# A change to a kernel

A Trainium2 kernel in Tile. Each change is traced through the code before it is run; then its result is given, and at the end why.

## The inputs

From the reference program:

~~~python
D_MODEL = 1024
BATCH = 1
SEQ = 1024
DEPTH = 1
GRID_W = 64
CTX_LEN = 256
D_BRANCH = D_MODEL // 2
NA_HEAD_DIM = 64
NA_HEADS = D_BRANCH // NA_HEAD_DIM
WIN_ROWS = 8
WIN_COLS = 16
Q_COLS = 16
BAND_COLS = min(Q_COLS + WIN_COLS, GRID_W)
SHORT_CONV_W = 3
CONF_CONV_W = 31
N_BRANCH = 3
EPS = 1e-6
NEG_INF = -1e30
A_Q = 0 * D_BRANCH
A_K = 1 * D_BRANCH
A_V = 2 * D_BRANCH
A_Z = 3 * D_BRANCH
B_B = 4 * D_BRANCH
B_C = 5 * D_BRANCH
B_V = 6 * D_BRANCH
B_Z = 7 * D_BRANCH
C_GLU = 8 * D_BRANCH
C_Z = 10 * D_BRANCH
GATES = 11 * D_BRANCH
D_IN = GATES + N_BRANCH * D_MODEL
kernel_name = 'hybrid_na_shortconv_conformer_dit'
_drawn_inputs = setup_inputs
def setup_inputs(seed: int = 0) -> dict:
    key = jax.random.key(seed)
    ks = jax.random.split(key, 20)
    def nrm(k, shape, scale):
        return jax.random.normal(k, shape, jnp.float32) * scale
    return {
        'x': nrm(ks[0], (BATCH, SEQ, D_MODEL), 1.0),
        'c': nrm(ks[1], (BATCH, D_MODEL), 1.0),
        'ctx': nrm(ks[2], (BATCH, CTX_LEN, D_MODEL), 1.0),
        'c_ctx': nrm(ks[3], (D_MODEL,), 1.0),
        'norm_g': 1.0 + nrm(ks[4], (DEPTH, D_MODEL), 0.05),
        'w_ada': nrm(ks[5], (DEPTH, D_MODEL, 3 * D_MODEL), D_MODEL ** -0.5),
        'b_ada': nrm(ks[6], (DEPTH, 3 * D_MODEL), 0.02),
        'w_in': nrm(ks[7], (DEPTH, D_MODEL, D_IN), D_MODEL ** -0.5),
        'q_norm_g': 1.0 + nrm(ks[8], (DEPTH, NA_HEAD_DIM), 0.05),
        'k_norm_g': 1.0 + nrm(ks[9], (DEPTH, NA_HEAD_DIM), 0.05),
        'rpb': nrm(ks[10], (DEPTH, NA_HEADS, 2 * WIN_ROWS - 1, 2 * WIN_COLS - 1), 0.1),
        'conv_short_w': nrm(ks[11], (DEPTH, SHORT_CONV_W, D_BRANCH), SHORT_CONV_W ** -0.5),
        'conv_conf_w': nrm(ks[12], (DEPTH, CONF_CONV_W, D_BRANCH), CONF_CONV_W ** -0.5),
        'conv_conf_b': nrm(ks[13], (DEPTH, D_BRANCH), 0.02),
        'ln_conf_g': 1.0 + nrm(ks[14], (DEPTH, D_BRANCH), 0.05),
        'ln_conf_b': nrm(ks[15], (DEPTH, D_BRANCH), 0.02),
        'w_out_a': nrm(ks[16], (DEPTH, D_BRANCH, D_MODEL), D_BRANCH ** -0.5),
        'w_out_b': nrm(ks[17], (DEPTH, D_BRANCH, D_MODEL), D_BRANCH ** -0.5),
        'w_out_c': nrm(ks[18], (DEPTH, D_BRANCH, D_MODEL), D_BRANCH ** -0.5),
        'w_o': nrm(ks[19], (DEPTH, D_MODEL, D_MODEL), D_MODEL ** -0.5),
    }
def setup_inputs(seed=0):
    import zlib
    import numpy as np
    out = dict(_drawn_inputs(seed))
    spreads = {}
    factors = {'ctx': 3.369,
     'q_norm_g': 8.0,
     'k_norm_g': 8.0,
     'rpb': 49.503,
     'conv_conf_b': 8.0,
     'ln_conf_g': 7.172,
     'ln_conf_b': 27.228}
    for name, (base, spread) in spreads.items():
        noise = np.random.default_rng([zlib.crc32(name.encode()), seed]).standard_normal(out[name].shape)
        drawn = base * np.exp(spread * noise) if base else spread * noise
        out[name] = __import__('jax').numpy.asarray(drawn.astype(out[name].dtype))
    for name, factor in factors.items():
        out[name] = (out[name] * factor).astype(out[name].dtype)
    return out
~~~

## The kernel

This version passes the check below. Parts that the changes do not touch are left out, as marked.

~~~python
from contextlib import ExitStack
import concourse.bass as bass
import concourse.tile as tile
from concourse import mybir
from concourse._compat import with_exitstack
from concourse.masks import make_identity
F32 = mybir.dt.float32
F32R = mybir.dt.float32r
BF16 = mybir.dt.bfloat16
AF = mybir.ActivationFunctionType
ALU = mybir.AluOpType
AX = mybir.AxisListType
PSUM = bass.MemoryType.PSUM
DRAM = bass.MemoryType.DRAM
P = 128
D = 1024
KT = 8
S = 1024
L = 256
EPS = 1e-6
HD = 64
IMG_W = 48
TYPE_OFF = (0, 288, 672)
MASK_N = 960
QB = 8
SPAN = 384
KINDS = ((TYPE_OFF[1], 3, 0, 0), (TYPE_OFF[0], 2, 0, SPAN), (TYPE_OFF[2] + 96, 2, 1, SPAN + 256))
FIRST_COL = (0, 8, 0)
BIAS_AT = (SPAN, 0, SPAN + 256)
SLOTS = 20
WARM = 10
NT = 2
ROWS = 15
LAG = 3
EARLY = 6
BEHIND = 4
RAW1 = 6
GATED = 6
CTX_AT = (8, 3, 3, 3)
CTX_ROWS = {5: 4, 4: 5, 3: 6, 2: 7, 1: 7, 0: 7}
@with_exitstack
def tile_hybrid(ctx: ExitStack, tc, x, xT, cx, cond, crow, ng, w_ada, b_ada, wqkv, wz,
# ... lines 43 to 45 left out
    cst = ctx.enter_context(tc.tile_pool(name="cst", bufs=1))
    hp_pool = ctx.enter_context(tc.tile_pool(name="hT", bufs=1, reuse_waits="tile"))
    edge = ctx.enter_context(tc.tile_pool(name="edge", bufs=1, side="right"))
    edge.tile([P, 32], F32, name="edge")
    rp = ctx.enter_context(tc.tile_pool(name="rp", bufs=6, side="right"))
    wctx = ExitStack()
    wp = wctx.enter_context(tc.tile_pool(name="w", bufs=9, side="right"))
    dram = ctx.enter_context(tc.tile_pool(name="dram", bufs=1, space=DRAM))
    mctx = ExitStack()
    ps_m = mctx.enter_context(tc.tile_pool(name="ps_m", bufs=2, space=PSUM))
    ps_q = mctx.enter_context(tc.tile_pool(name="ps_q", bufs=1, space=PSUM))
    small = cst.tile([P, 56], F32, name="pad0")
    ident = cst.tile([P, P], F32, name="ident")
    make_identity(nc, ident)
    half_neg = cst.tile([P, 8], F32, name="half_neg")
    pool.memset(half_neg, -0.5)
    def const(src, shape, name):
        t = cst.tile(shape, F32, name=name)
        nc.sync.dma_start(t, src)
        return t
    def rsqrt_mean(dst, ss, n, k):
        pool.tensor_scalar(out=dst, in0=ss, scalar1=1.0 / n, scalar2=EPS, op0=ALU.mult, op1=ALU.add)
        state["pow"] = pool.tensor_tensor(out=dst, in0=dst, in1=half_neg[:, :k], op=ALU.pow)
    def split_chunk(src, n, lo_eng, raw=None):
        wp = state["wp"]
        if raw is None:
            raw = wp.tile([P, 384], F32, tag="wr", name="wr", bufs=3)
            nc.sync.dma_start(raw[:, :n], src)
        hi = wp.tile([P, 384], F32R, tag="wh", name="wh")
        act.copy(hi[:, :n], raw[:, :n])
        lo = wp.tile([P, 384], F32R, tag="wl", name="wl")
        lo_eng.tensor_tensor(out=lo[:, :n], in0=raw[:, :n], in1=hi[:, :n].bitcast(F32), op=ALU.subtract)
        return hi, lo
    def load_w(src, kts, lo_eng):
        parts = []
        for k0 in range(0, kts, 3):
            n = min(3, kts - k0)
            hi, lo = split_chunk(src[:, k0 * P : (k0 + n) * P], n * P, lo_eng)
            for i in range(n):
                parts.append((hi[:, i * P : (i + 1) * P], lo[:, i * P : (i + 1) * P]))
        return parts
    def mm3(ps, terms):
        n = len(terms)
        for i, (ah, al, bh, bl) in enumerate(terms):
            pe.matmul(ps, ah, bh, start=i == 0, stop=False)
            pe.matmul(ps, ah, bl, start=False, stop=False)
            pe.matmul(ps, al, bh, start=False, stop=i == n - 1)
    def qkv_weights(hp):
        return [split_chunk(wqkv[hp, :, k * 384 : (k + 1) * 384], 384, (dve, pool)[k % 2]) for k in range(KT)]
    vd = [dram.tile([S, P], F32, name=f"vd{i}") for i in range(4)]
    yad = [dram.tile([P, S], F32, name=f"yad{i}") for i in range(4)]
    ud = [dram.tile([P, S], F32, name=f"ud{i}") for i in range(4)]
    zad = [dram.tile([P, S], F32, name=f"zad{i}") for i in range(4)]
    zbd = [dram.tile([P, S], F32, name=f"zbd{i}") for i in range(4)]
    ysd = [dram.tile([P, S], F32, name=f"ysd{i}") for i in range(4)]
    zcd = [dram.tile([P, S], F32, name=f"zcd{i}") for i in range(4)]
    cvd = [dram.tile([P, S], F32, name=f"cvd{i}") for i in range(4)]
    gd = [dram.tile([P, S], F32, name=f"gd{i}") for i in range(3 * KT)]
    td = [[dram.tile([P, 512], F32, name=f"td{i}{j}") for j in range(4)] for i in range(4)]
    ZA, BG, CG, BV, BZ, CA, CGL, CZ, GT = 0, 4, 8, 12, 16, 20, 24, 28, 32
# ... lines 106 to 108 left out
    def pairs():
        g = iter(gate_no)
        two_gates = lambda: ("gate", next(g), next(g))
        for i in range(4):
            if i % 2 == 0:
                yield "bz", i, i + 1
            yield "b_start", i, None
            yield two_gates()
            yield "b_end", i, next(g)
        for i in range(4):
            yield ("cz", i, i + 1) if i % 2 == 0 else ("za", i - 1, i)
            yield two_gates()
    plan = list(pairs())
    whole_groups = (0, 10)
    ahead_of = [n for n in range(len(plan)) if n not in whole_groups]
    last_gates = gate_no[20:]
    def lead(n):
        kind, i, _ = plan[n]
        return {"bz": BZ, "b_start": CG, "gate": GT, "b_end": BG, "cz": CZ, "za": ZA}[kind] + i
    state = {"wp": wp}
    qg8 = cst.tile([P, 1], F32, name="qg8")
    kgn = cst.tile([P, 1], F32, name="kgn")
    def qkv(hp, w=None, cts=None, first=(), mid=None):
        w = w or qkv_weights(hp)
        qT = a1.tile([P, QB, P], F32, tag="qT", name="qT")
        kT = a1.tile([P, 8, P], F32, tag="kT", name="kT")
        kcT = a1.tile([P, L], F32, tag="kcT", name="kcT")
        tms = []
        def image(ts):
            for t in ts:
# ... lines 139 to 141 left out
                else:
                    ps = ps_m.tile([P, 512], F32, tag="m", name="ps")
                    mm3(ps[:, :384], [(hcols(0, k, sl), hcols(1, k, sl), w[k][0], w[k][1]) for k in range(KT)])
                tm = a1.tile([P, 256], F32, tag="tm", name="tm", bufs=5)
                raw = a1.tile([P, 384], F32, tag="raw", name="raw", bufs=3)
# ... lines 147 to 150 left out
                if t % 4 == 3:
                    hf = t // 4
                    ps = ps_q.tile([P, 512], F32, tag="q", name="psq")
# ... lines 154 to 157 left out
                    ps = ps_q.tile([P, 512], F32, tag="q", name="psk")
# ... lines 159 to 163 left out
        def values():
            vb = a1.tile([P, 8, P], F32, tag="vb", name="vb")
            vsrc = vd[hp].rearrange("(r j c) d -> j r c d", r=16, j=8, c=8)
            for j in range(8):
                state["vb"] = nc.sync.dma_start(vb[:, j, :], vsrc[j])
            return vb
        def context():
            if not state["vc"]:
                a1.tile([P, 2 * L], F32R, tag="cht", name="cht", bufs=4)
            state["vc"] = 1
            vc = [a1.tile([P, 2, P], F32R, tag=f"vc{h}", name="vc") for h in range(2)]
            pc = [ps_m.tile([P, 512], F32, tag="m", name="psc"), ps_q.tile([P, 512], F32, tag="q", name="psc")]
            for k in range(KT):
                if cts:
                    cht = cts[k // 2][:, k % 2]
                else:
                    cht = a1.tile([P, 2 * L], F32R, tag="cht", name="cht", bufs=4)
# ... lines 181 to 188 left out
            pst_ = ps_q.tile([P, 512], F32, tag="q", name="pskc")
            raws = []
            for t in range(2):
                tm = a1.tile([P, 256], F32, tag="tm", name="tmc", bufs=5)
                raw = a1.tile([P, 384], F32, tag="raw", name="rawc", bufs=3)
# ... lines 194 to 199 left out
            for t, raw in enumerate(raws):
                for h in range(2):
# ... lines 202 to 204 left out
                    act.copy(hi, src)
                    with tc.issue_after(state["kc"][0].ins):
                        pool.tensor_tensor(out=lo, in0=src, in1=hi.bitcast(F32), op=ALU.subtract)
            return vc
# ... lines 209 to 217 left out
        state[hp] = (qT, kT, kcT, vb, vc)
    def norm(ps, dst, n):
        sq = a1.tile([P, 256], F32, tag="sqh", name="sqh", bufs=1)
        state["sq"] = act.activation(sq[:, : n * HD], ps, AF.Square)
        ss = cst.tile([P, 4], F32, tag="ssh", name="ssh", bufs=3)
        state["red"] = dve.tensor_reduce(out=ss[:, :n], in_=sq[:, : n * HD].rearrange("p (h d) -> p h d", d=HD), axis=AX.X, op=ALU.add)
        rsqrt_mean(ss[:, :n], ss[:, :n], HD, n)
        dve.tensor_tensor(out=dst.rearrange("p (h d) -> p h d", d=HD), in0=ps.rearrange("p (h d) -> p h d", d=HD),
                          in1=ss[:, :n].rearrange("p (h o) -> p h o", o=1).broadcast_to([P, n, HD]), op=ALU.mult)
    hlf = [[hp_pool.tile([P, 2, 512], F32R, name=f"ha{k}") for k in range(KT)]]
    def hcols(part, k, sl):
        o = sl.start // 512
        return hlf[o][k][:, part, sl.start - o * 512 : sl.stop - o * 512]
    chd = dram.tile([KT, P, 2 * L], F32, name="chd")
    def tmp(name="tmp"):
        return rp.tile([P, 512], F32, tag="tmp", name=name)
    mkd = dram.tile([2, P, MASK_N], F32, name="mkd")
    rpd = dram.tile([8, HD, 16, IMG_W], F32, name="rpd")
    def eight_columns():
        nc.sync.dma_start(mkd.rearrange("w (h c) n -> h w (c n)", c=8), mask.rearrange("h (r w c) n -> (h r) w (c n)", w=2, c=8))
        nc.sync.dma_start(rpd.rearrange("a (r c) k m -> (a r) (c k m)", c=8),
                          rpbs.rearrange("a (r w c) k m -> w (a r) (c k m)", w=2, c=8)[0])
    a1ctx = ExitStack()
    a1 = a1ctx.enter_context(tc.tile_pool(name="a1", bufs=1))
    A_t = cst.tile([P, KT, 2], F32, name="A_t")
    state["vc"] = 0
    B_t = cst.tile([P, KT, 2], F32, name="B_t")
    def glu(i):
        for _ in glu_steps(i, lambda src: load_w(src, KT, pool), lambda name: ps_m.tile([P, 512], F32, tag="m", name=name)):
            pass
# ... lines 248 to 263 left out
    with tc.tile_pool(name="st", bufs=1) as st, tc.tile_pool(name="ps_t", bufs=1, space=PSUM) as pst:
        zr = rp.tile([P, 512], F32R, tag="tmp", name="zr")
        dve.tensor_copy(zr, half_neg[:, 0:1].broadcast_to([P, 512]))
        warm = pst.tile([P, 512], F32, tag="t", name="warm", bufs=NT)
        for i in range(WARM):
            pe.matmul(warm, zr[:, :P], zr, start=True, stop=True)
        def row4k(name, dt=F32):
            return st.tile([P, D], dt, tag="row", name=name, bufs=ROWS)
        def four(t):
            return t.rearrange("p (a b n) -> p a b n", a=2, b=2)
        def two(t):
            return t.rearrange("p (a n) -> p a n", a=2)
        cond_t = const(cond, [P, KT, 2], "cond_t")
        cst.tile([P, KT, 2], F32, name="sig")
        act.activation(cond_t, cond_t, AF.Silu)
        def silu_rows(i):
            r = st.tile([P, D], F32, name=("sc", "sc1")[i])
            for h in range(2):
                ps = pst.tile([P, 512], F32, tag="t", name="c_ps", bufs=NT)
                for k in range(4):
                    pe.transpose(out=ps[:, k * P : k * P + P], in_=cond_t[:, 4 * h + k, i : i + 1].broadcast_to([P, P]), identity=ident)
                if i:
                    act.copy(r[:, B512[h]], ps)
                else:
                    dve.tensor_copy(r[:, B512[h]], ps)
            return four(r)
        def load_w_ada(k):
            ws = []
            for j in (1, 0):
                w = four(hp_pool.tile([P, D], F32, tag=f"hb{7 - 2 * k - j}", name="wada") if 2 * k + j < EARLY else row4k("wada"))
                nc.sync.dma_start(w, four(w_ada[j, k]))
                ws.append(w)
            return ws
        def load_x(src, t, x_):
            nc.sync.dma_start(x_, four(src[t * P : (t + 1) * P, :]))
            return x_
        def normed(xt, eng=dve):
            sq = st.tile([P, 2, 2, 256], BF16, tag="sq", name="sq")
            n = state["x"] = state.get("x", -1) + 1
            ss, rs = small[:, n : n + 1], small[:, 10 + n : 11 + n]
            act.activation(sq, xt, AF.Square, accum_out=ss)
            rsqrt_mean(rs, ss, D, 1)
            if eng is act:
                act.activation(xt, xt, AF.Identity, scale=rs)
            else:
                eng.tensor_scalar(out=xt, in0=xt, scalar1=rs, scalar2=None, op0=ALU.mult)
            return xt
        def modulated(k, tiles, i, hi, lo, on=act, sub=dve):
            n = len(tiles) * P
            pt = pst.tile([P, 512], F32, tag="t", name="xT_ps", bufs=NT)
            for j, xt in enumerate(tiles):
                pe.transpose(out=pt[:, j * P : (j + 1) * P], in_=xt[:, k // 4, k % 4 // 2, k % 2 * P : k % 2 * P + P], identity=ident)
            a, b = A_t[:, k, i : i + 1], B_t[:, k, i : i + 1]
            act.activation(hi, pt[:, :n], AF.Identity, bias=b, scale=a)
            xh = st.tile([P, 512], F32, tag="xh", name="xh", bufs=3)
            if on is act:
                act.activation(xh[:, :n], pt[:, :n], AF.Identity, bias=b, scale=a)
            else:
                dve.tensor_scalar(out=xh[:, :n], in0=pt[:, :n], scalar1=a, scalar2=b, op0=ALU.mult, op1=ALU.add)
            sub.tensor_tensor(out=lo, in0=xh[:, :n], in1=hi.bitcast(F32), op=ALU.subtract)
        sc = silu_rows(0)
        ng_t = const(ng, [P, KT], "ng_t")
        b_t = const(b_ada, [P, 24], "b_t")
        b1 = cst.tile([P, KT], F32, name="b1")
        pool.tensor_scalar(out=b1, in0=b_t[:, 8:16], scalar1=1.0, scalar2=None, op0=ALU.add)
        x0 = [load_x(x, t, four(a1.tile([P, D], F32, tag=("qT", "kT", "vb")[t], name="xt")) if t < 3 else four(row4k("xt"))) for t in range(4)]
        wa = [load_w_ada(0)]
        scx = silu_rows(1)
        first = [ps_m.tile([P, 512], F32, tag="m", name="ps") for t in range(2)]
        first += [pst.tile([P, 512], F32, tag="k", name="ps", bufs=3) for t in range(3)]
        first.append(ps_q.tile([P, 512], F32, tag="q", name="ps"))
        dx = small[:, 36:52].rearrange("p (k j) -> p k j", j=2)
        w0 = []
        def image_ada(k):
            junk = st.tile([P, 2, 2, 256], BF16, tag="junk", name="junk", bufs=1)
            da = small[:, 20 + 2 * k : 22 + 2 * k]
            for j in range(2):
                dve.scalar_tensor_tensor(out=junk, in0=wa[k][j], scalar=1.0, in1=sc, op0=ALU.mult, op1=ALU.mult,
                                         accum_out=da[:, j : j + 1])
            dve.tensor_scalar(out=A_t[:, k, 0:1], in0=da[:, 0:1], scalar1=b1[:, k : k + 1], scalar2=ng_t[:, k : k + 1], op0=ALU.add, op1=ALU.mult)
            state["ada"] = dve.tensor_scalar(out=B_t[:, k, 0:1], in0=da[:, 1:2], scalar1=b_t[:, k : k + 1], scalar2=None, op0=ALU.add)
        def ctx_ada(i):
            k, j = i // 2, i % 2
            junk = st.tile([P, 2, 2, 256], BF16, tag="junk", name="junk", bufs=1)
            dve.scalar_tensor_tensor(out=junk, in0=wa[k][j], scalar=1.0, in1=scx, op0=ALU.mult, op1=ALU.mult, accum_out=dx[:, k, j : j + 1])
        image_ada(0)
        for xt in x0:
            normed(xt)
        x1 = []
        def outer(k, ts):
            for t in ts:
                o, sl = first[t][:, :384], slice(t * P, t * P + P)
                pe.matmul(o, hcols(0, k, sl), w0[k][0], start=k == 0, stop=False)
                pe.matmul(o, hcols(0, k, sl), w0[k][1], start=False, stop=False)
                pe.matmul(o, hcols(1, k, sl), w0[k][0], start=False, stop=k == KT - 1)
        gated = []
        def load_rows(src, quarters=None):
            if quarters:
                hi, lo = ([t[:, i] for t in quarters[2 * n : 2 * n + 2] for i in range(2)] for n in range(2))
            else:
                hi, lo = ([t[:, o : o + 256] for o in range(0, D, 256)] for t in (row4k("ghi", F32R), row4k("glo", F32R)))
            for o in range(4):
                raw = wp.tile([P, 384], F32, tag="wr", name="wr", bufs=3)
                state["rows"] = nc.sync.dma_start(raw[:, :256], src[:, o * 256 : o * 256 + 256])
                act.copy(hi[o], raw[:, :256])
                dve.tensor_tensor(out=lo[o], in0=raw[:, :256], in1=hi[o].bitcast(F32), op=ALU.subtract)
            return [(hi[k // 2][:, k % 2 * P : k % 2 * P + P], lo[k // 2][:, k % 2 * P : k % 2 * P + P]) for k in range(KT)]
        hlf.append([])
        def second(k):
            hlf[1].append(hp_pool.tile([P, 2, 512], F32R, tag=f"hb{k}", name=f"hb{k}"))
            modulated(k, x1, 0, hcols(0, k, slice(512, 768)), hcols(1, k, slice(512, 768)))
            outer(k, (4, 5))
        for k in range(KT):
            raw = tmp("wraw")[:, :384]
            nc.sync.dma_start(raw, wqkv[0, :, k * 384 : k * 384 + 384])
            if k:
                wa.append(load_w_ada(k))
                image_ada(k)
            w0.append([wp.tile([P, 384], F32R, tag=t, name=t) for t in ("wh", "wl")])
            act.copy(w0[k][0], raw)
            with tc.issue_after(state["ada"].ins):
                dve.tensor_tensor(out=w0[k][1], in0=raw, in1=w0[k][0].bitcast(F32), op=ALU.subtract)
            modulated(k, x0, 0, hcols(0, k, B512[0]), hcols(1, k, B512[0]))
            outer(k, range(4))
            with tc.issue_after(state["ada"].ins):
                for i in CTX_ROWS:
                    if CTX_ROWS[i] == k:
                        ctx_ada(i)
            if k == 1:
                x1 += [normed(load_x(x, t, four(row4k("xt"))), act) for t in (4, 5)]
            if k >= LAG:
                second(k - LAG)
            if k == GATED:
                gated.append(load_rows(wz[CGL], [a1.tile([P, 2, 256], F32R, tag="cht", name="grow", bufs=4) for _ in range(4)]))
            if k == KT - 1:
                x2 = [normed(load_x(x, t, four(row4k("xt"))), act) for t in (6, 7)]
        for k in range(KT - LAG, KT):
            second(k)
        late = [i ^ 1 for i in range(2 * KT) if i ^ 1 not in CTX_ROWS]
# ... lines 403 to 406 left out
        def rest_image():
            for k in range(KT):
                modulated(k, x2, 0, hcols(0, k, slice(768, S)), hcols(1, k, slice(768, S)), (act, dve)[k % 2])
                with tc.issue_after(state["ada"].ins):
                    for i in late[: 1 + k % 2]:
                        ctx_ada(late.pop(0))
        rest_image()
        xc = [normed(load_x(cx, t, four(row4k("xt"))), (dve, act)[t]) for t in range(2)]
        pool.tensor_tensor(out=A_t[:, :, 1], in0=dx[:, :, 0], in1=b1, op=ALU.add)
        pool.tensor_tensor(out=A_t[:, :, 1], in0=A_t[:, :, 1], in1=ng_t, op=ALU.mult)
        pool.tensor_tensor(out=B_t[:, :, 1], in0=dx[:, :, 1], in1=b_t[:, :8], op=ALU.add)
        ch0 = []
        def context_h():
            for k in range(0, KT, 2):
                c = two(row4k("ch0", F32R))
                for i in range(2):
                    modulated(k + i, xc, 1, c[:, i, :L], c[:, i, L:], dve, pool)
                state["chd"] = nc.sync.dma_start(chd[k : k + 2].rearrange("k p n -> p k n"), c.bitcast(F32))
                ch0.append(c)
        def middle():
            g = glu_steps(0, lambda src: gated.pop() if gated else load_rows(src), lambda name: pst.tile([P, 512], F32, tag="k", name=name, bufs=3))
            for c in (0, 1, 0):
                context_h() if c else next(g, None)
            with tc.issue_after(state["rows"].ins):
                eight_columns()
        w1raw = []
        for k in range(0, RAW1, 2):
            r = row4k("w1raw")
            nc.sync.dma_start(r[:, :768], wqkv[1, :, k * 384 : k * 384 + 768])
            w1raw += [r[:, :384], r[:, 384:768]]
# ... lines 437 to 439 left out
    with tc.tile_pool(name="at", bufs=1, reuse_waits="tile") as at, \
            tc.tile_pool(name="ps_s", bufs=1, space=PSUM) as ps_s, \
            tc.tile_pool(name="ps_p", bufs=2, space=PSUM) as ps_p:
        mk = at.tile([P, 768], BF16, name="mk")
        o = 0
        for src, j, w, _ in KINDS:
# ... lines 446 to 450 left out
        for h in range(2):
            t = at.tile([P, SPAN + 512], F32, name=f"bias{h}")
            with tc.issue_after(state["kc"][0].ins):
                pool.memset(t, 1e30)
            biases.append(t)
        qlz = []
        for h in range(2):
            t = at.tile([P, QB, P], F32R, name=f"qlz{h}")
            with tc.issue_after(state["kc"][0].ins):
                pool.memset(t[HD - h * HD : P - h * HD].bitcast(F32), 0.0)
            qlz.append(t)
        phl = [at.tile([P, SLOTS, P], F32R, name=n) for n in ("phi", "plo")]
        def stacks(hp, h):
# ... lines 464 to 466 left out
            qd = at.tile([P, QB, P], F32R, tag=f"qd{h}", name="qd")
            ql = qlz[h]
            ks = at.tile([P, 8, P], F32R, tag=f"ks{h}", name="ks")
            kc = at.tile([P, L], F32R, tag=f"kc{h}", name="kc")
            vs = at.tile([P, 8, P], F32R, tag=f"vs{h}", name="vs")
# ... lines 472 to 481 left out
        def bias_of(head):
            t = biases[head % 2]
            for r0 in (0, 6):
                img = at.tile([P, 320], F32, tag="img", name="img", bufs=2)[:, : 6 * IMG_W].rearrange("p (r m) -> p r m", m=IMG_W)
# ... lines 486 to 497 left out
        def near(b):
            return max(0, b - 1), min(QB, b + 2)
        def scores(b0, qd, ql, ks, kc, bias):
            sc = ps_s.tile([P, 2, L], F32, tag="sc", name="sc")
            mn = cst.tile([P, 8], F32, tag="mn", name="mn", bufs=4)
            pts = []
            for i in range(2):
                pe.matmul(sc[:, i], qd[:, b0 + i], kc, start=True, stop=False)
                pe.matmul(sc[:, i], ql[:, b0 + i], kc, start=False, stop=True)
            dve.tensor_reduce(out=mn[:, 0:2], in_=sc, axis=AX.X, op=ALU.min)
            for i in range(2):
                b = b0 + i
# ... lines 510 to 512 left out
                sl = ps_s.tile([P, 512], F32, tag="sl", name="sl")
                pe.matmul(sl[:, :n], qd[:, b], ks[:, j0:j1], start=True, stop=False)
                pe.matmul(sl[:, :n], ql[:, b], ks[:, j0:j1], start=False, stop=True)
                pt = at.tile([P, SPAN + L], F32, tag="pt", name="pt", bufs=4)
                pl, pc = pt[:, SPAN - n : SPAN], pt[:, SPAN:]
                dve.tensor_tensor_reduce(pl, sl[:, :n], bias[:, o : o + n], 1.0, mn[:, i : i + 1], ALU.add, ALU.min, mn[:, 2 + i : 3 + i])
                e = act.activation(pc, sc[:, i], AF.Exp, bias=mn[:, 2 + i : 3 + i], scale=-1.0, accum_out=mn[:, 4 + 2 * i : 5 + 2 * i])
                act.activation(pl, pl, AF.Exp, bias=mn[:, 2 + i : 3 + i], scale=-1.0, accum_out=mn[:, 5 + 2 * i : 6 + 2 * i])
                pts.append((pt, n))
            state.setdefault("exp", e)
# ... lines 523 to 527 left out
        def turned(srcs, hi, lo, dims):
            pp = ps_p.tile([P, 512], F32, tag="pp", name="pp")
            for c, src in enumerate(srcs):
                pe.transpose(out=pp[:, c * P : c * P + P], in_=src, identity=ident)
            v = pp[:, : len(srcs) * P].rearrange("p (c n) -> p c n", c=dims)
            act.copy(hi, v)
            dve.tensor_tensor(out=lo, in0=v, in1=hi.bitcast(F32), op=ALU.subtract)
        def attend(hp):
            ya = at.tile([P, 16, 64], F32, tag="ya", name="ya", bufs=1)
            for h in range(2):
                bias = bias_of(2 * hp + h)
                with tc.issue_after(state["exp"].ins) if hp == 0 and h else ExitStack():
                    qd, ql, ks, kc, vs, vc = stacks(hp, h)
                hs = slice(h * HD, h * HD + HD)
                os = slice(HD - h * HD, P - h * HD)
                for half in range(2):
                    q0, k0 = 4 * half, 3 * half
                    py = ps_s.tile([P, 512], F32, tag="py", name="py")
                    sent = []
                    def weigh(w, s0, s1, o, last=False):
                        for part in phl:
                            state["py"] = pe.matmul(py[:, o * P : (o + s1 - s0) * P], w, part[:, s0:s1].rearrange("p s n -> p (s n)"),
                                                    start=not sent, stop=last and part is phl[1], skip_group_check=True)
                            sent.append(1)
                    def keys(j):
                        a, b = max(q0, j - 1), min(q0 + 4, j + 2)
                        s0 = 2 * (j - k0) + a - q0
                        weigh(vs[:, j], s0, s0 + b - a, a - q0)
# ... lines 556 to 578 left out
        def quarter_bank():
            state["qb"] = state.get("qb", 0) + 1
            if state["qb"] % 3 == 0:
                return ps_q.tile([P, 512], F32, tag="q", name="qps")
            return ps_m.tile([P, 512], F32, tag="m", name="qps")
        def quarter_part(part, n, w, ps):
# ... lines 585 to 592 left out
            if part == 0:
                p1d[n] = dst = dram.tile([P, 512], F32, name=f"p1d{n}")
# ... lines 595 to 598 left out
            else:
                c11d[n] = dst = dram.tile([P, 512], F32, name=f"c11d{n}")
                act.copy(t, ps)
            nc.sync.dma_start(dst, t)
        def first_quarters(ns):
            begun = None
            for n in (*ns, None):
                new = None
                if n is not None:
                    new = n, load_w(wz[lead(n)], KT, pool), quarter_bank()
                    quarter_part(0, *new)
                if begun:
                    quarter_part(1, *begun)
                begun = new
        def h_sums(j):
            def whole(o, k):
                t = tmp("hsum")
                pool.tensor_tensor(out=t, in0=hlf[o][k][:, 0].bitcast(F32), in1=hlf[o][k][:, 1].bitcast(F32), op=ALU.add)
                return t
            def less(i, a, b):
                pool.tensor_tensor(out=b, in0=a, in1=b, op=ALU.subtract)
                nc.sync.dma_start(td[i][j], b)
# ... lines 621 to 626 left out
            less(3, b21, t1)
        with tc.issue_after(state["kc"][0].ins), tc.issue_after(state["kc"][1].ins), tc.issue_after(state["kc"][2].ins):
            attend(0)
        for hp in range(4):
# ... lines 631 to 650 left out
    tp = ctx.enter_context(tc.tile_pool(name="tp", bufs=1, reuse_waits="tile"))
    sctx = ExitStack()
    sp = sctx.enter_context(tc.tile_pool(name="sp", bufs=1, reuse_waits="tile"))
# ... lines 654 to 657 left out
    def s512(name, tag="s", bufs=5, dt=F32):
        return sp.tile([P, 512], dt, tag=tag, name=name, bufs=bufs)
    def split(hi, lo, src, eng):
        act.copy(hi, src)
        eng.tensor_tensor(out=lo, in0=src, in1=hi.bitcast(F32), op=ALU.subtract)
    def sub(eng, dst, a, b):
        eng.tensor_tensor(out=dst, in0=a, in1=b, op=ALU.subtract)
    def pair(t):
        return t[:, 0], t[:, 1]
# ... lines 667 to 669 left out
    T = [[pair(tp.tile([P, 2, 512], F32R, tag=f"T{i}", name=f"T{i}", bufs=4)) for j in range(4)] for i in (1, 2, 3)]
    T4 = [pair(hlf[1][j]) for j in range(4)]
    def load_t(blocks, i):
        for j in range(4):
            hi, lo = blocks[j]
            nc.sync.dma_start(lo.bitcast(F32), td[i][j])
            split(hi, lo, lo.bitcast(F32), dve)
# ... lines 677 to 679 left out
    for ct in (BZ, BZ + 1):
        r = sp.tile([P, S], F32, tag="y", name="wry", bufs=2)
# ... lines 682 to 687 left out
    for src in (early[0], early_s[1]):
        ahead.append([s512(n, "hs", 4, F32R) for n in ("ah", "al")])
        split(*ahead[-1], src, dve)
    with tc.issue_after(state["py"].ins):
        first_quarters(ahead_of[-BEHIND:])
    mctx.close()
    wctx.close()
    gctx = ExitStack()
    wq = ctx.enter_context(tc.tile_pool(name="wq", bufs=1, side="right", reuse_waits="tile"))
    pctx = gctx
    ps_g = gctx.enter_context(tc.tile_pool(name="ps_g", bufs=5, space=PSUM, reuse_waits="tile"))
    ps_h = gctx.enter_context(tc.tile_pool(name="ps_h", bufs=1, space=PSUM, reuse_waits="tile"))
    ps_c = gctx.enter_context(tc.tile_pool(name="ps_c", bufs=1, space=PSUM, reuse_waits="tile"))
    def desk(name):
        return ps_h.tile([P, 512], F32, tag="h", name=name)
    def bank(name):
        return ps_g.tile([P, 512], F32, tag="g", name=name)
    def conv_steps():
        for i in range(4):
            u = sp.tile([P, 1056], F32, tag="upad", name="upad", bufs=2)
# ... lines 708 to 710 left out
            acc = ps_c.tile([P, S], F32, tag="cv", name="cv")
# ... lines 712 to 723 left out
    def conv_step(n):
        for _ in range(n):
            next(conv, None)
    def wsplit(src, eng):
        hi = wq.tile([P, 512], F32R, tag="wh", name="wh", bufs=8)
        lo = wq.tile([P, 512], F32R, tag="wl", name="wl", bufs=8)
        split(hi, lo, src, eng)
        return hi, lo
    def product(ps, w, blocks, first, last):
        for j in range(4):
            ks = slice(j * P, j * P + P)
            wh, wl = w[0][:, ks], w[1][:, ks]
            bh, bl = blocks[j]
            pe.matmul(ps, wh, bh, start=first and j == 0, stop=False, skip_group_check=True)
            pe.matmul(ps, wh, bl, start=False, stop=False, skip_group_check=True)
            pe.matmul(ps, wl, bh, start=False, stop=last and j == 3, skip_group_check=True)
    def add(ps, t, name):
        o = tmp(name)
        dve.tensor_tensor(out=o, in0=ps, in1=t, op=ALU.add)
        return o
    def ev(name):
        return sp.tile([P, 512], F32, tag="ev", name=name, bufs=4)
    def raw_rows():
        state["wr"] = state.get("wr", 0) + 1
        if state["wr"] % 4 == 0:
            return sp.tile([P, D], F32, tag="wrs", name="wrs")
        return wq.tile([P, D], F32, tag="wr", name="wr", bufs=3)
    def group(ct0, ct1, use0, use1, raw=None, sums=None, wa=None, wf=None, n=None):
        p1 = s512("p1", "hs", 4)
        if not raw:
            raw = []
            if n is not None:
                nc.sync.dma_start(p1, p1d[n])
            for ct in (ct0, ct1):
# ... lines 758 to 768 left out
        if n is None:
            a = bank("ga")
            product(a, wa or wsplit(a11, pool), B11, True, True)
            act.copy(p1, a)
        else:
# ... lines 774 to 808 left out
    def of(kind, name, dt=F32R):
        tag = homes[kind][turn[kind] % len(homes[kind])]
        turn[kind] += 1
        if tag[0] == "T":
            return tp.tile([P, S], dt, tag=tag, name=name, bufs=4)
        return hp_pool.tile([P, S], dt, tag=tag, name=name)
    def loaded_y(i, name):
        hi, lo = of("yb", name), of("yb", name)
        nc.sync.dma_start(lo.bitcast(F32), ysd[i])
        for b in range(2):
            split(hi[:, B512[b]], lo[:, B512[b]], lo[:, B512[b]].bitcast(F32), dve)
        return hi, lo
    def a_load(i):
        hi, lo = (of(("ya1", "ya0")[i // 2], "ya") for _ in range(2))
        nc.sync.dma_start(hi.bitcast(F32), yad[i])
        nc.sync.dma_start(lo.bitcast(F32), zad[i])
        return hi, lo
    def a_result(hi, lo):
        for b in range(2):
            sl = B512[b]
            t = tmp("yz")
            pool.tensor_tensor(out=t, in0=hi[:, sl].bitcast(F32), in1=lo[:, sl].bitcast(F32), op=ALU.mult)
            split(hi[:, sl], lo[:, sl], t, pool)
            yield
    yb_s, cv, wnext = [], [], {}
    def w_raw(br, dm):
        r = wq.tile([P, D], F32, tag="wr", name="wro", bufs=3)
        for n in range(2):
            nc.sync.dma_start(r[:, B512[n]], wout[br, dm + n])
        for n in range(2):
            wnext[br, dm + n] = r[:, B512[n]]
    def cut(w):
        return [(w[0][:, k * P : k * P + P], w[1][:, k * P : k * P + P]) for k in range(w[0].shape[-1] // P)]
    def w_merge(br, dm):
        if (br, dm) not in wnext:
            w_raw(br, dm)
        w = wnext[br, dm]
        if not isinstance(w, list):
            w = cut(wsplit(w, dve if dm % 2 else pool))
            wnext[br, dm] = w
        return w
    def last_two(cts, uses):
        raw, sums = [], []
        for n, (ct0, ct1) in enumerate(cts):
            r = []
            for ct in (ct0, ct1):
                t = sp.tile([P, S], F32, tag="y", name="wry", bufs=2) if n else wq.tile([P, D], F32, tag="wr", name="wr", bufs=3)
# ... lines 856 to 859 left out
        def s_(n, a, b, op, name):
            t = s512(name)
            pool.tensor_tensor(out=t, in0=a, in1=b, op=op)
            return t
# ... lines 864 to 909 left out
    def run(*args, **kw):
        g = group(*args, **kw)
        next(g)
        if open_:
            next(open_.pop(), None)
        next(g)
        open_.append(g)
    def gate_out(i):
        def use(b, t):
            o = tmp("gate") if b == 0 else t
            act.activation(o, t, AF.Tanh, scale=0.5)
            nc.sync.dma_start(gd[i][:, B512[b]], o)
        return use
    def silu_out(dst):
        def use(b, t):
            o = tmp("silu")
            act.activation(o, t, AF.Silu)
            nc.sync.dma_start(dst[:, B512[b]], o)
        return use
    def b_start(n, i):
        u = sp.tile([P, 1026], F32, tag="bu", name="bu", bufs=1)
# ... lines 931 to 933 left out
        def meet(b, t):
            if b == 0 and b not in held and n not in c11d:
                c = tmp("c11")
                act.copy(c, t)
                t = c
            if b in held:
                pool.tensor_tensor(out=u[:, 1 + b * 512 : 513 + b * 512], in0=held[b], in1=t, op=ALU.mult)
            held[b] = t
        run(CG + i, BV + i, meet, meet, n=ahead_n(n))
        return u
    def ahead_n(n):
        return n if n in p1d else None
    def b_end(n, i, g, u):
        y = sp.tile([P, S], F32, tag="y", name="by", bufs=2)
        act.activation(y, u[:, 0:S], AF.Identity, scale=cs_t[:, i, 0:1])
        for j in (1, 2):
            dve.scalar_tensor_tensor(out=y, in0=u[:, j : j + S], scalar=cs_t[:, i, j : j + 1], in1=y, op0=ALU.mult, op1=ALU.add)
        def last(b, t):
            z = ev("zb")
            nc.sync.dma_start(z, zbd[i][:, B512[b]])
            (pool if b or n in c11d else dve).tensor_tensor(out=z, in0=t, in1=z, op=ALU.mult)
            pool.tensor_tensor(out=z, in0=z, in1=y[:, B512[b]], op=ALU.mult)
            nc.sync.dma_start(ysd[i][:, B512[b]], z)
        run(BG + i, GT + g, last, gate_out(g), n=ahead_n(n))
    for n, (kind, i, j) in enumerate(plan):
# ... lines 959 to 965 left out
        else:
            ct, dst = {"bz": (BZ, zbd), "za": (ZA, zad), "cz": (CZ, zcd)}[kind]
            if n == 0:
                kw.update(raw=early, sums=early_s, wa=ahead[0], wf=ahead[1])
            run(ct + i, ct + j, silu_out(dst[i]), silu_out(dst[j]), **kw)
    next(open_.pop(), None)
    conv_step(200)
    rest = last_gates
# ... lines 974 to 977 left out
    bp = ctx.enter_context(tc.tile_pool(name="bp", bufs=1, reuse_waits="tile"))
    ps_x = ctx.enter_context(tc.tile_pool(name="ps_x", bufs=6, space=PSUM, reuse_waits="tile"))
    ps_l = ctx.enter_context(tc.tile_pool(name="ps_l", bufs=2, space=PSUM, reuse_waits="tile"))
    def big(name, n=S, dt=F32):
        return bp.tile([P, n], dt, tag="big", name=name, bufs=8)
    lng_t = const(lng, [P, 4], "lng_t")
    lnb_t = const(lnb, [P, 4], "lnb_t")
    ones = bp.tile([P, P], F32, name="ones")
    onesr = bp.tile([P, P], F32R, name="onesr")
    pool.memset(ones, 1.0)
    act.copy(onesr, ones)
    def loaded(src, name, t=None):
        t = big(name) if t is None else t
        nc.sync.dma_start(t, src)
        return t
    mt = [None] * KT
    M11, M21, M22, MT1, MT2, MT3, MT4, t4 = ([None] * 4 for _ in range(8))
    def halves(t):
        return t[:, :512], t[:, 512:]
    def part(blocks, j, kind, src):
        blocks[j] = halves(of(kind, "mb"))
        split(*blocks[j], src, dve)
    def merge(br, ys, beside=lambda dm, b: None):
        for dm in range(KT):
# ... lines 1002 to 1005 left out
            for b in range(2):
                sl = B512[b]
                ps = ps_x.tile([P, 512], F32, tag="x", name="ops") if dm or br != 1 else ps_l.tile([P, 512], F32, tag="l", name="ops")
# ... lines 1009 to 1018 left out
    def blocks(dm, b, ps):
# ... lines 1020 to 1033 left out
        else:
            M22[j] = halves(hp_pool.tile([P, S], F32R, tag=f"ha{dm}", name="mb"))
# ... lines 1036 to 1043 left out
    gate = cst.tile([P, KT], F32, name="gate")
    def ltmp(name):
        return bp.tile([P, 512], F32, tag="ltmp", name=name, bufs=2)
    def col_sums(src_fn, res):
        for b in range(2):
            ps = ps_l.tile([P, 512], F32, tag="l", name="sums")
            ready = []
            def total(i, hi, lo):
                pe.matmul(ps, onesr, hi, start=i == 0, stop=False)
                pe.matmul(ps, onesr, lo, start=False, stop=i == 3)
            for i in range(4):
                s = src_fn(i, b)
                hi = bp.tile([P, 512], F32R, tag="lnh", name="lnh", bufs=3)
                lo = bp.tile([P, 512], F32R, tag="lnl", name="lnl", bufs=3)
                split(hi, lo, s, dve)
                ready.append((i, hi, lo))
                if i:
                    total(*ready.pop(0))
                yield
            total(*ready.pop(0))
            res.append(ps)
    def square(i, b):
        t = ltmp("sq")
        act.activation(t, cv[i][:, B512[b]], AF.Square)
        return t
    def norm_steps():
# ... lines 1070 to 1077 left out
        var = cst.tile([P, KT], F32, name="var")
        for b in range(2):
            for t in range(4):
                j = ltmp("junk")
                dve.tensor_tensor_reduce(j[:, :P], sums[b][:, t * P : (t + 1) * P], ident, 1.0, 0.0, ALU.mult, ALU.add,
                                         var[:, b * 4 + t : b * 4 + t + 1])
# ... lines 1084 to 1098 left out
        for b in range(2):
            ps = ps_l.tile([P, 512], F32, tag="l", name="rstd")
# ... lines 1101 to 1115 left out
    def gate_steps():
        cr = big("cr")
        nc.sync.dma_start(cr, crow[0:1, :].broadcast_to([P, D]))
        crs = big("crs")
        act.activation(crs, cr, AF.Silu)
        for k in range(KT):
            gw = big("gw")
            nc.sync.dma_start(gw, w_ada[2, k])
            yield
            dve.tensor_tensor_reduce(gw, gw, crs, 1.0, 0.0, ALU.mult, ALU.add, gate[:, k : k + 1])
        dve.tensor_tensor(out=gate, in0=gate, in1=b_t[:, 16:24], op=ALU.add)
        dve.tensor_scalar(out=gate, in0=gate, scalar1=0.5, scalar2=None, op0=ALU.mult)
# ... lines 1128 to 1130 left out
    def a_steps():
        for i in range(4):
            yield from a_result(*a_parts[i])
            ya_s.append(a_parts[i])
    asteps = a_steps()
    def beside_b(dm, b):
        if dm < 2:
            a_parts.append(a_load(2 * dm + b))
        else:
            next(asteps, None)
        for _ in range(3 if dm > 1 else 0):
            next(steps, None)
        if dm > 2 or dm + b == 3:
            next(gsteps, None)
    def beside_a(dm, b):
        for _ in range(2):
            next(steps, None)
# ... lines 1148 to 1154 left out
    def m_splits(j):
        with tc.issue_after(state["fin"].ins):
            t2, t3 = halves(mt[j])
            for blk, src in ((MT2, t2), (MT3, t3), (MT4, t4[j])):
                blk[j] = halves(hp_pool.tile([P, S], F32R, tag=f"ha{j}", name="mb") if blk is MT4 else of("yb", "mb"))
                ps = ps_l.tile([P, 512], F32, tag="l", name="copy")
                act.copy(ps, src)
                split(*blk[j], ps, dve)
    def fin_bank(name):
        return ps_x.tile([P, 512], F32, tag="x", name=name)
    def w_sum(name, a, b, op):
        state["ws"] = state.get("ws", 0) + 1
        t = bp.tile([P, 512], F32, tag=("lnh", "lnl")[state["ws"] % 2], name=name, bufs=3)
        pool.tensor_tensor(out=t, in0=a, in1=b, op=op)
        return t
    def w_rows(n):
        out_ = []
        for i in range(2):
            r = wq.tile([P, D], F32, tag="wr", name="wrf", bufs=3)
            nc.sync.dma_start(r, wo[2 * n + i])
            out_ += halves(r)
        return out_
    def put(dm, b, ps, base):
        o = tmp("o")
        dve.scalar_tensor_tensor(out=o, in0=ps, scalar=gate[:, dm : dm + 1], in1=base, op0=ALU.mult, op1=ALU.add)
        nc.sync.dma_start(out[dm, :, B512[b]], o)
# ... lines 1181 to 1206 left out
        def corner():
            e = fin_bank("fe")
            product(e, wsplit(s4, dve), M22, True, True)
            return e
# ... lines 1211 to 1256 left out
def arrays(i):
# ... lines 1258 to 1260 left out
    w_in, w_ada = a["w_in"][0], a["w_ada"][0]
    x = a["x"][0]
    rp = np.pad(a["rpb"][0], ((0, 0), (4, 5), (8, 9)))
    sh, sr, sc = rp.strides
    rp = np.lib.stride_tricks.as_strided(rp[:, 7:, 15:], (8, 8, 16, 16, IMG_W), (sh, -sr, -sc, sr, sc))
    return {
# ... lines 1267 to 1279 left out
        "qg": c(np.tile(a["q_norm_g"][0], 2).reshape(P, 1)),
        "kg": c(np.tile(a["k_norm_g"][0], 2).reshape(P, 1)),
# ... lines 1282 to 1289 left out
def build(ins):
    import concourse.bacc as bacc
    nc = bacc.Bacc("TRN2", target_bir_lowering=False, num_devices=1, dynamic_dma_scratch_size=1024)
    aps = {n: nc.dram_tensor(f"in_{n}", v.shape, F32, kind="ExternalInput").ap() for n, v in ins.items()}
    out = nc.dram_tensor("out_0", (KT, P, S), F32, kind="ExternalOutput").ap()
    with tile.TileContext(nc, schedule_with_timeline_sim=True) as tc:
        tile_hybrid(tc, **aps, out=out)
    return nc
def kernel(**inputs):
    from concourse.bass_utils import run_bass_kernel_spmd
    import numpy as np
    ins = arrays(inputs)
    nc = build(ins)
    r = run_bass_kernel_spmd(nc, [{f"in_{n}": v for n, v in ins.items()}], core_ids=[0])
    return np.ascontiguousarray(r.results[0]["out_0"].reshape(D, S).T).reshape(1, S, D)
~~~

## The check

Each version is built for the chip and then run in the instruction-level simulator with its race detector on. The run must end, and the outputs must be finite and agree with the reference within bounds. A version can fail by a data race, a semaphore race, a deadlock, NaN or inf, wrong values, a read of memory that it has not written, or a refusal by the build. The simulator fills memory that was never written with NaN and refuses most reads of bytes that still belong to an earlier tile. Tile gives a tile its slot at its first write; tiles of one tag take their slots in the order in which the code first writes them, while other ready work may be reordered; a deadlock over slots is found when the kernel is built.

## Change 1, to the kernel above

~~~diff
--- before.py
+++ after.py
@@ -35,9 +35,9 @@
 EARLY = 6
 BEHIND = 4
 RAW1 = 6
-GATED = 6
+GATED = 7
 CTX_AT = (8, 3, 3, 3)
-CTX_ROWS = {5: 4, 4: 5, 3: 6, 2: 7, 1: 7, 0: 7}
+CTX_ROWS = {}
 @with_exitstack
 def tile_hybrid(ctx: ExitStack, tc, x, xT, cx, cond, crow, ng, w_ada, b_ada, wqkv, wz,
                 wout, wo, qg, kg, rpbs, mask, cs, cf, cfb, lng, lnb, out):
@@ -313,7 +313,7 @@
             pt = pst.tile([P, 512], F32, tag="t", name="xT_ps", bufs=NT)
             for j, xt in enumerate(tiles):
                 pe.transpose(out=pt[:, j * P : (j + 1) * P], in_=xt[:, k // 4, k % 4 // 2, k % 2 * P : k % 2 * P + P], identity=ident)
-            a, b = A_t[:, k, i : i + 1], B_t[:, k, i : i + 1]
+            a, b = (A_t[:, k, 1:2], B_t[:, k, 1:2]) if i else (AB[:, k, 0:1], AB[:, k, 1:2])
             act.activation(hi, pt[:, :n], AF.Identity, bias=b, scale=a)
             xh = st.tile([P, 512], F32, tag="xh", name="xh", bufs=3)
             if on is act:
@@ -326,8 +326,13 @@
         b_t = const(b_ada, [P, 24], "b_t")
         b1 = cst.tile([P, KT], F32, name="b1")
         pool.tensor_scalar(out=b1, in0=b_t[:, 8:16], scalar1=1.0, scalar2=None, op0=ALU.add)
+        ab = cst.tile([P, 2, KT, 2], F32, name="ab")
+        pool.memset(ab[:, 1], 1.0)
+        for src, t in ((b1, ab[:, 0, :, 0:1]), (b_t[:, :8], ab[:, 0, :, 1:2]), (ng_t, ab[:, 1, :, 0:1])):
+            pool.tensor_copy(t, src.rearrange("p (k o) -> p k o", o=1))
+        AB = cst.tile([P, KT, 2], F32, name="AB")
+        wa = [load_w_ada(0)]
         x0 = [load_x(x, t, four(a1.tile([P, D], F32, tag=("qT", "kT", "vb")[t], name="xt")) if t < 3 else four(row4k("xt"))) for t in range(4)]
-        wa = [load_w_ada(0)]
         scx = silu_rows(1)
         first = [ps_m.tile([P, 512], F32, tag="m", name="ps") for t in range(2)]
         first += [pst.tile([P, 512], F32, tag="k", name="ps", bufs=3) for t in range(3)]
@@ -338,10 +343,10 @@
             junk = st.tile([P, 2, 2, 256], BF16, tag="junk", name="junk", bufs=1)
             da = small[:, 20 + 2 * k : 22 + 2 * k]
             for j in range(2):
-                dve.scalar_tensor_tensor(out=junk, in0=wa[k][j], scalar=1.0, in1=sc, op0=ALU.mult, op1=ALU.mult,
-                                         accum_out=da[:, j : j + 1])
-            dve.tensor_scalar(out=A_t[:, k, 0:1], in0=da[:, 0:1], scalar1=b1[:, k : k + 1], scalar2=ng_t[:, k : k + 1], op0=ALU.add, op1=ALU.mult)
-            state["ada"] = dve.tensor_scalar(out=B_t[:, k, 0:1], in0=da[:, 1:2], scalar1=b_t[:, k : k + 1], scalar2=None, op0=ALU.add)
+                state["ada"] = dve.scalar_tensor_tensor(out=junk, in0=wa[k][j], scalar=1.0, in1=sc, op0=ALU.mult, op1=ALU.mult,
+                                                        accum_out=da[:, j : j + 1])
+            pool.tensor_tensor(out=da, in0=da, in1=ab[:, 0, k], op=ALU.add)
+            pool.tensor_tensor(out=AB[:, k], in0=da, in1=ab[:, 1, k], op=ALU.mult)
         def ctx_ada(i):
             k, j = i // 2, i % 2
             junk = st.tile([P, 2, 2, 256], BF16, tag="junk", name="junk", bufs=1)
@@ -393,10 +398,10 @@
                 x1 += [normed(load_x(x, t, four(row4k("xt"))), act) for t in (4, 5)]
             if k >= LAG:
                 second(k - LAG)
+            if k == KT - 1:
+                x2 = [normed(load_x(x, t, four(row4k("xt"))), act) for t in (6, 7)]
             if k == GATED:
                 gated.append(load_rows(wz[CGL], [a1.tile([P, 2, 256], F32R, tag="cht", name="grow", bufs=4) for _ in range(4)]))
-            if k == KT - 1:
-                x2 = [normed(load_x(x, t, four(row4k("xt"))), act) for t in (6, 7)]
         for k in range(KT - LAG, KT):
             second(k)
         late = [i ^ 1 for i in range(2 * KT) if i ^ 1 not in CTX_ROWS]
~~~

### Trace

1. The diff, hunk by hunk.
- Constants: `GATED` 6→7, and `CTX_ROWS` becomes empty. This moves six `ctx_ada` calls, which read the `wada` tiles (tags `hb2`..`hb7`) and write `dx`, a view of `small[:, 36:52]`.
- `modulated`: the image operands come from `AB` and the context operands from column 1 of `A_t`/`B_t`.
- New `cst` tiles `ab` [P,2,8,2] and `AB` [P,8,2], with a Pool memset and three Pool copies. `wa = [load_w_ada(0)]` moves before `x0`.
- `image_ada`: two DVE `tensor_scalar` become two Pool `tensor_tensor`. `state["ada"]` is now the DVE reduction.
- `x2` is loaded before the gated rows at k = 7.

2. Are the new operands legal and correct? `ab[:, 0, k]` and `da` are both [P,2] F32 in SBUF, so Pool touches no PSUM, which the Trainium skill's PSUM page forbids it. `b1.rearrange("p (k o) -> p k o", o=1)` gives [P,8,1], as does `ab[:, 0, :, 0:1]`. The memset fills `ab[:, 1]` with 1.0, then the copy puts `ng_t` in its column 0. For k = 0: column 0 is (da0 + b1)·ng and column 1 is (da1 + b)·1. The removed code gave the same two values. The load order `for j in (1, 0)` puts the scale matrix in `wa[k][0]`, which feeds `da[:, 0:1]`. The arithmetic holds.

3. Who writes `AB[:, k]` before `modulated(k, x0, 0, ...)`? `image_ada(0)` runs before the loop, and `image_ada(k)` is called under `if k:` before `modulated`. `second(k - LAG)` and `rest_image` use indices already written. Context reads use `A_t[:, k, 1:2]`, written by Pool from `dx`. Column 0 of both is no longer written, and no printed line reads it. The ordering between Pool, DVE and ACT is tracked dependency on `small` and `AB`; on Pool, the second instruction reads the same partitions of `da` that the first wrote. Growth is 128 + 64 bytes per partition in `cst`, which is small.

4. Does `state["ada"]` still exist at each `issue_after`, on a fitting engine? It is set in both trips of `for j in range(2)`, so it ends as the j = 1 reduction on DVE. The subtraction for `w0[k][1]` and `ctx_ada` are also DVE instructions. `image_ada(0)` precedes the loop, so the name exists at k = 0. With `CTX_ROWS` empty, that block traces nothing.

5. Can the early `wada` slots deadlock? `2 * k + j < EARLY` puts k = 0 in `hb6`, `hb7`; k = 1 in `hb4`, `hb5`; k = 2 in `hb2`, `hb3`. Formerly `ctx_ada(5)` ran at k = 4, before `second(2)` wrote the new `hb2` at k = 5. Now the read by `ctx_ada(5)` stands in `rest_image`, after `second(2)` in the code. So the new `hb2` waits for a later instruction. Does that instruction wait for `second(2)`? `ctx_ada(5)` needs `wa[2][1]`, `scx`, a `junk` slot, and the DVE edge to `image_ada(7)`. `junk` (one slot) follows `image_ada(0)`..`(7)` and then the earlier late calls, none of which reads an `hlf` tile.

6. `image_ada(7)` needs `wa[7]` in tag `row`. Rows taken by then: `x0[3]` 1, `x1` 2, `wada` for k = 3..7 10, total 13. `x2` makes 15, equal to `ROWS = 15`. Nothing has to be released first. The `t` banks (NT = 2) can be held by `second(2)` and `second(3)`, which stalls `modulated(7, x0)`, but no `ctx_ada` needs a `t` bank at that point. `xh` slots may be held too, again without reaching `ctx_ada`. Other ready work may pass, so there is delay but no cycle.

7. Do the gated rows conflict with the new order? They use four `cht` slots and `wr` slots, while `x2` uses `row`. The two tags are disjoint, and `gated` is filled before `middle` can pop it. `wa[0]` before `x0` involves hb tags against `qT`, `kT`, `vb` and one row. Both reorderings are harmless.

8. Are all sixteen `dx` columns written? `late = [i ^ 1 for i in range(2 * KT) if i ^ 1 not in CTX_ROWS]` formerly excluded 0..5 and had 10 entries: 7, 6, 9, 8, ..., 15, 14. It now has 16: 1, 0, 3, 2, ..., 13, 12, 15, 14. The consumer is `for i in late[: 1 + k % 2]: ctx_ada(late.pop(0))`.
- Trip k = 0 takes 1 (entry 1).
- Trip k = 1 takes 2 (0, 3).
- Trip k = 3 takes 2 (5, 4), six in all.
- Trip k = 7 takes 2 (11, 10), giving 4·(1 + 2) = 12 in all.

Formerly 12 places served 10 entries, and the slice ran out harmlessly. Now 13, 12, 15, 14 remain in `late`.

9. Does another printed line take these four? The loop over `CTX_ROWS` makes no call. Four lines between `late` and `rest_image` are left out, and what they do is not known; no printed line drains the rest. After `rest_image()` comes `xc`, then Pool at once reads `dx[:, :, 0]` and `dx[:, :, 1]`, all eight k. Columns 12..15 of `dx` are `small[:, 48:52]`. Other printed writers of `small` reach columns 0..19 (`normed`) and 20..35 (`da`). `small` is created with no memset. So for k = 6 and 7, both values are read unwritten on the printed lines.

10. Where does it go? `A_t[:, 6:8, 1]` and `B_t[:, 6:8, 1]` become the scale and bias of `modulated(k + i, xc, 1, ...)` in `context_h`, hence `ch0` and `chd`, which feed the context keys and values. The fill value is NaN, so every attention row touching the context would carry it. The read of bytes without a writer comes first.

11. Weighing: the hb-slot reversal delays work but closes no cycle, and the new Pool arithmetic matches the old. The count of 16 against 12 is schedule-independent on the printed lines, so it ranks first. It is expected to show as a read of never-written `small[:, 48:52]`, with NaN as its consequence. The forecast is a failure by unwritten memory; the four omitted lines keep some doubt.

Verdict before the run: it reads memory that it has not written, or goes out of bounds (chance of passing: 36 in 100).

### Result

The version read memory that it had not written, or went out of bounds.

~~~text
RuntimeError: Attempt to read data for sbuf tensor pad0_79 (id: 6) accessed memory that's partially uninitialized
~~~

## Trying a fix

Steps 8 and 9 found this: `pad0_79` is `small`, partially uninitialized, as 12 calls served 16 entries of `late` and left `small[:, 48:52]`. A repair must make all sixteen calls before Pool reads `dx`; the slice in `rest_image` is where they run short.

~~~diff
--- before.py
+++ after.py
@@ -414,5 +414,5 @@
                 modulated(k, x2, 0, hcols(0, k, slice(768, S)), hcols(1, k, slice(768, S)), (act, dve)[k % 2])
                 with tc.issue_after(state["ada"].ins):
-                    for i in late[: 1 + k % 2]:
+                    for i in late[:2]:
                         ctx_ada(late.pop(0))
         rest_image()
~~~

Eight trips of two calls serve all sixteen entries, so every column of `dx` has a writer before Pool reads it. The slice is a copy, so popping inside the loop is safe. The calls add no tile tag and no `row` slot; they pass through the single `junk` slot and the existing `wada` tiles. The remaining risk is a slot cycle through the late `hb` releases, or a fault the unwritten read hid. Both weigh less than the count that is now exact. Chance of passing: 85 in 100.

The patched version passed the check.

The pass confirms that two calls per trip fill all of `dx` and that the extra calls bring no deadlock or race; the patched version was not run on a chip. The patch cures the fault. It gives up the single call on even trips, and keeps every hunk of the change. A loop over what is left of `late`, before `xc`, should also serve, by the code; it was not run.

## Why change 1 failed

The deciding rule, from the check, is that a version can fail by a read of memory that it has not written, as Pool's read of `dx` does here; the count comes from the code. The kernel before the change offered the same 12 places, but only 10 entries had to pass through them, because `CTX_ROWS` took the other six.

A chip would be harmed too, by the code: leftover bytes would enter the context scale and bias for k = 6 and 7. That is not run.

The trace in hindsight. The forecast was right. Steps 8 and 9 decided it, and the pass of the patched version bears their count out.

Step 5 is false in "before `second(2)` wrote the new `hb2`" as applied to `ctx_ada(5)`. `load_w_ada` appends j = 1 first, so `wa[2][1]` is the j = 0 tile in `hb3`, whose new writer is `second(3)` at k = 6; `hb2` belongs to `ctx_ada(4)`. The results settle its doubt: the failing version was built and ran as far as this read, and the patched version ran to its end, so no slot deadlock was found.

Step 9 left four left-out lines open. The message and the pass fit its reading that they do not drain the rest.

To carry over. When a change moves work from one list into another that is drained a fixed number of entries per trip, count entries against drained places, and trace any left over to the bytes they alone write.
